# A change to a kernel

A Trainium2 kernel in raw Bass. Each change is traced through the code before it is run; then its result is given, and at the end why.

## The inputs

From the reference program:

~~~python
D_MODEL = 1024
BATCH = 1
SEQ = 256
DEPTH = 2
GRID_W = 64
CTX_LEN = 256
EPS = 1e-6
N_MOD = 6
HEAD_DIM = 64
N_Q_HEADS = 8
N_KV_HEADS = 2
Q_PER_KV = N_Q_HEADS // N_KV_HEADS
WINDOW = 128
ATTN_BLOCK = 128
BAND = 3 * ATTN_BLOCK
ROPE_BASE = 10000.0
FNET_GROUPS = 4
FNET_GROUP_DIM = 128
FNET_WIDTH = FNET_GROUPS * FNET_GROUP_DIM
HYENA_WIDTH = 512
HYENA_ORDER = 2
SHORT_CONV = 3
FILTER_EMB = 33
FILTER_BANDS = (FILTER_EMB - 1) // 2
FILTER_HIDDEN = 64
DECAY_TARGET = 1e-2
FAST_DECAY_PCT = 0.3
SLOW_DECAY_PCT = 1.5
ATTN_WIDTH = N_Q_HEADS * HEAD_DIM
KV_WIDTH = N_KV_HEADS * HEAD_DIM
N_BRANCHES = 3
Q_OFF = 0
K_OFF = Q_OFF + ATTN_WIDTH
V_OFF = K_OFF + KV_WIDTH
F_OFF = V_OFF + KV_WIDTH
H_OFF = F_OFF + FNET_WIDTH
G_OFF = H_OFF + (HYENA_ORDER + 1) * HYENA_WIDTH
IN_WIDTH = G_OFF + N_BRANCHES * D_MODEL
N_EXPERTS = 16
N_GROUPS = 4
EXPERTS_PER_GROUP = N_EXPERTS // N_GROUPS
TOP_K = 2
EXPERT_FF = 1024
EXPERT_BLOCK = 128
~~~

The reference program's inputs, by name, type and shape:

~~~text
x: float32 [1, 256, 1024]
c: float32 [1, 1024]
ctx: float32 [1, 256, 1024]
c_ctx: float32 [1024]
w_mod: float32 [2, 1024, 6144]
b_mod: float32 [2, 6144]
norm_mix: float32 [2, 1024]
norm_ffn: float32 [2, 1024]
w_in: float32 [2, 1024, 5888]
attn_sink: float32 [2, 8]
conv_w: float32 [2, 3, 1536]
conv_b: float32 [2, 1536]
filt_w1: float32 [2, 33, 64]
filt_b1: float32 [2, 64]
filt_freq: float32 [2, 64]
filt_w2: float32 [2, 64, 64]
filt_b2: float32 [2, 64]
filt_w3: float32 [2, 64, 2048]
hyena_bias: float32 [2, 2, 512]
w_branch_attn: float32 [2, 512, 1024]
w_branch_fnet: float32 [2, 512, 1024]
w_branch_hyena: float32 [2, 512, 1024]
w_out: float32 [2, 1024, 1024]
w_router: float32 [1024, 16]
b_router: float32 [16]
w_exp_gate: float32 [2, 16, 1024, 1024]
w_exp_up: float32 [2, 16, 1024, 1024]
w_exp_down: float32 [2, 16, 1024, 1024]
norm_final: float32 [1024]
~~~

## The kernel

This version passes the check below. Parts that the changes do not touch are left out, as marked.

~~~python
from contextlib import ExitStack
import concourse.bass as bass
from concourse import mybir
F32 = mybir.dt.float32
F32R = mybir.dt.float32r
I32 = mybir.dt.int32
ALU = mybir.AluOpType
ACT = mybir.ActivationFunctionType
AX = mybir.AxisListType
P = 128
D = 1024
KB = D // P
SEQ = 256
DEPTH = 2
HD = 64
# ... lines 16 to 20 left out
CH = 512
SLOT = KB * CH
HALF = SLOT // 2
N_RAW, N_SPLIT = 6, 3
PER_EXPERT = 12
PER_LAYER = PER_EXPERT * NE
# ... lines 27 to 38 left out
C_EXP = C_MASK + 2 * 512
C_END = C_EXP + 64
# ... lines 41 to 50 left out
        for half in range(2):
# ... lines 52 to 99 left out
        for half in range(2):
# ... lines 101 to 105 left out
        for half in range(2):
            job("act", "hT", l, 1, tb, half)
    for tb in T:
        job("act", "r", l, tb)
    job("dve", "cnt", l)
    return out
def filter_jobs(l, g):
# ... lines 113 to 124 stand in the diff
        jobs += [(n, "dve") for n in ([(kind, l, i)] if kind == "mod" else filter_jobs(l, i))]
    for l in range(DEPTH):
        jobs += plan_jobs(l)
    order = [n for n, _ in jobs]
    taker = dict(jobs)
    DONE = {n: i + 1 for i, n in enumerate(order)}
    TAKEN, seen = {}, {"act": 0, "dve": 0}
    for n in order:
        seen[taker[n]] += 1
        TAKEN[n] = seen[taker[n]]
# ... lines 135 to 137 left out
    mix = []
# ... lines 139 to 142 left out
    layer_start = []
    for l in range(DEPTH):
        layer_start.append(len(mix))
        last = tokens_of(l)[-1]
        for c in ("v", "x1", "x2", "q", "kv", "f"):
            mix.append((("in", l, c), w_in(l, c, 0, 256 if c == "kv" else CH), ("in", l, c, 3 if c == "kv" else last)))
        for br, (g, wb) in enumerate((("ga", "w_branch_attn"), ("gf", "w_branch_fnet"), ("gh", "w_branch_hyena"))):
            mix.append((("g", l, br, 0), w_in(l, g, 0, CH), ("g", l, br, 0, last)))
            mix.append((("g", l, br, 1), w_in(l, g, 1, CH), ("g", l, br, 1, last)))
            mix.append((("b", l, br), A[wb][l].rearrange("(k p) n -> p k n", p=P), ("b", l, br, 1, last)))
        for n in range(2):
            mix.append((("o", l, n), A["w_out"][l, :, n * CH:(n + 1) * CH].rearrange("(k p) n -> p k n", p=P),
                        ("o", l, n, last)))
    slot_at, loads, base_loads, n_mix = {}, [0] * N_RAW, [], 0
# ... lines 157 to 169 stand in the diff
        def sb(name, shape, dt=F32):
            return ctx.enter_context(nc.sbuf_tensor(name, shape, dt))
        def sem(name):
            return ctx.enter_context(nc.semaphore(name))
        bank = [ctx.enter_context(nc.psum_tensor(f"bank{i}", [P, 512], F32)) for i in range(8)]
# ... lines 175 to 184 left out
        const = sb("const", [P, C_END])
# ... lines 186 to 197 left out
        filt = lent(0, 2048).rearrange("p (d t n) -> p d t n", d=2, t=2)
        filt_pm = lent(2048, 2048).rearrange("p (d t n) -> p d t n", d=2, t=2)
        filt_abs = lent(4096, 2048).rearrange("p (d t n) -> p d t n", d=2, t=2)
# ... lines 201 to 206 left out
        hid = lent(11264, 1024).rearrange("p (i n) -> p i n", i=4)
# ... lines 208 to 219 left out
        A_bc = work[:, 0:2048].rearrange("p (s n) -> p s n", s=2)
        B_bc = work[:, 2048:4096].rearrange("p (s n) -> p s n", s=2)
# ... lines 222 to 226 left out
        PT = work[:, 2048:3072].rearrange("p (i k n) -> p i k n", i=2, k=4)
# ... lines 228 to 252 left out
        def parts(name, shape, at):
            return nc.alloc_sbuf_tensor_at(name, shape, F32R, offset=at)
# ... lines 255 to 259 left out
        xsT_lo = parts("xsT_lo", [P, 2, KB, P], work_at)
        final_w = mixed[:, 2048:3072]
        final_rows = mixed[:, 0:2048].rearrange("p (i n) -> p i n", i=2)
        m_hi = parts("m_hi", [P, 4, 2 * CH], ring_at + 4 * 2 * SLOT)
        m_lo = parts("m_lo", [P, 2 * SLOT], ring_at)
# ... lines 265 to 272 stand in the diff
        fcol = sb("fcol", [64, DEPTH, 3])
        stat = sb("stat", [P, 5, 4])
        att = sb("att", [P, 2, 6, NH])
        rt = mixed[:, 6144:7168].rearrange("p (i n) -> p i n", i=16)
        rt4 = sb("rt4", [P, 8, 16])
        rt1 = sb("rt1", [P, 8, 4])
        w_tok = sb("w_tok", [P, 2, 4])
        idx_tok = sb("idx_tok", [P, 2, 4], I32)
        tok_id = sb("tok_id", [P, 4], I32)
        idx_exp = sb("idx_exp", [P, NE], I32)
        idx_over = sb("idx_over", [P, 1], I32)
        zero_i = work[:, 7680:7680 + ROWS_PER_PART].bitcast(I32)
        most = sb("most", [P, 1], I32)
        pace = c_raw[:, 0, :]
        idx_beyond = c_act[:, 0:4, :].rearrange("p k s -> p (k s)").rearrange("p (i t) -> p i t", i=2).bitcast(I32)
        spec_dram = nc.dram_tensor("spec_dram", (DEPTH, P, 2 * 5 * HY), F32, kind="Internal").ap()
        x_dram = nc.dram_tensor("x_dram", (P * 2, D), F32, kind="Internal").ap()
        mod_dram = nc.dram_tensor("mod_dram", (DEPTH, 2, 6, D), F32, kind="Internal").ap()
        hp_dram = nc.dram_tensor("hp_dram", (DEPTH * 2, SEQ + 2, 3 * HY), F32, kind="Internal").ap()
        ys_dram = nc.dram_tensor("ys_dram", (P * NE, D), F32, kind="Internal").ap()
        ys_over = [nc.dram_tensor(f"ys_over{l}", (P * NE * OVER_BLOCKS[l], D), F32, kind="Internal").ap()
                   for l in range(DEPTH)]
        h2_of = [nc.dram_tensor(f"h2_dram{l}", (P * len(tokens_of(l)), D), F32, kind="Internal").ap() for l in range(DEPTH)]
        row_tok_of = [nc.dram_tensor(f"row_tok{l}", (P * ROWS_PER_PART, 1), I32, kind="Internal").ap()
                      for l in range(DEPTH)]
# ... lines 298 to 304 stand in the diff
        dve_step = sem("dve_step")
        act_step = sem("act_step")
        mod_stored = sem("mod_stored")
        zero_ready = sem("zero_ready")
        zero_stored = sem("zero_stored")
        ab_loaded = sem("ab_loaded")
# ... lines 311 to 317 left out
        sin_in = sem("sin_in")
        spec_stored = sem("spec_stored")
        spec_loaded = sem("spec_loaded")
        x_loaded = sem("x_loaded")
        x_stored = sem("x_stored")
        split_hi = sem("split_hi")
        split_lo = sem("split_lo")
        split_used = sem("split_used")
        hT_high = sem("hT_high")
        mT_high = sem("mT_high")
        sin_out = sem("sin_out")
        abs_ready = sem("abs_ready")
# ... lines 330 to 352 left out
        lo_done = sem("lo_done")
# ... lines 354 to 366 left out
        out_stored = sem("out_stored")
        over = [{n: sem(f"over{l}_{n}") for n in ("w", "idx", "xs", "xt", "xe", "gu", "s", "h", "ht", "he", "d", "ys",
                                                  "st", "got", "pace")} for l in range(DEPTH)]
        ctx.enter_context(nc.allow_non_contiguous_dma(reason="small vectors laid along the partitions"))
# ... lines 371 to 377 stand in the diff
                return w[l, e, :, n * CH:(n + 1) * CH].rearrange("(k p) n -> p k n", p=P)
            return w[l, bass.ds(e, 1), :, n * CH:(n + 1) * CH].rearrange("o (k p) n -> p (o k) n", p=P)
        def slot(s, cols=CH):
            return ring[:, s * SLOT:s * SLOT + KB * cols].rearrange("p (k n) -> p k n", k=KB)
# ... lines 382 to 386 left out
        def quarter(key, q):
            cols = 256 if key[0] == "in" and key[2] == "kv" else CH
            at = slot_at[key][0] * SLOT + q * 2 * cols
            return slice(at, at + 2 * cols), 2 * cols
# ... lines 391 to 400 left out
        def position(e, p):
            if isinstance(e, int) and e == 0:
                return p
            return (p + 2 - (8 if isinstance(e, int) and e == NE else 0)) % N_RAW
        def turns(e):
# ... lines 406 to 416 stand in the diff
                for b in range(2):
# ... lines 418 to 423 stand in the diff
                    .then_inc(convw_loaded, 16)
                for tb in T:
                    if i >= 2:
                        sp.wait_ge(conv_done, i - 1)
# ... lines 428 to 431 left out
                    i += 1
            n = 0
            for l in range(DEPTH):
                until = layer_start[l + 1] if l + 1 < DEPTH else len(mix)
# ... lines 436 to 455 stand in the diff
                        sp.wait_ge(lo_done, ready_at(e, p) + (l * PER_LAYER - N_RAW))
                    sp.dma_start(raw(i), quarter_w(l, EXPERT_W[p // 4], e if p < 8 else e - 1, p % 4))\
                        .then_inc(slot_loaded[i], 16)
                def turn(e):
                    for p in range(turns(e)):
                        load(e, p)
                turn(0)
                turn(1)
                with sp.Fori(2, NE) as e:
# ... lines 465 to 472 stand in the diff
                with sp.If(busiest > P):
                    sp.wait_ge(w_used, (l + 1) * PER_LAYER)
                    def load_all(e, done):
                        if done is not None:
                            sp.wait_ge(o["d"], done)
                        for c, (name, half) in enumerate(EXPERT_CHUNKS):
                            sp.dma_start(slot(c), expert_w(l, name, e, half)).then_inc(o["w"], 16)
# ... lines 480 to 486 left out
                    sp.wait_ge(o["d"], NE * OVER_BLOCKS[l])
            sp.wait_ge(final_ready, 1)
            sp.dma_start(out[0, 0:P, :], final_rows[:, 0, :]).then_inc(out_stored, 16)
            sp.wait_ge(final_ready, 2)
            sp.dma_start(out[0, P:2 * P, :], final_rows[:, 1, :]).then_inc(out_stored, 16)
# ... lines 492 to 500 stand in the diff
                (norm_rows[:, :, 1, :], A["norm_ffn"].partition_broadcast(2)),
                (wr[:, :, :], A["w_router"].rearrange("(k p) e -> p k e", p=P)),
                (br_bc[:, :], A["b_router"].partition_broadcast(P)),
                (sink[:, :, :], A["attn_sink"].partition_broadcast(P)),
                (tok_id[:, :], A["k_tok"]),
                (fcol[:, :, 0], A["filt_b1"].rearrange("l h -> h l")),
            ]
            for dst, src in small:
                pool.dma_start(dst, src).then_inc(small_loaded, 16)
            pool.dma_start(fcol[:, :, 1], A["filt_freq"].rearrange("l h -> h l")).then_inc(filt_loaded, 16)
            pool.dma_start(fcol[:, :, 2], A["filt_b2"].rearrange("l h -> h l")).then_inc(filt_loaded, 16)
# ... lines 512 to 519 left out
            for l in range(DEPTH):
                if l > 0:
                    pool.wait_ge(dve_took, TAKEN[("f3", l - 1, 1, 1, 1)])
                for dst, src in ((w1, A["filt_w1"][l]), (w2, A["filt_w2"][l]), (w3, A["filt_w3"][l]),
                                 (feats, A["k_feats"]), (decay, A["k_decay"].rearrange("p (i n) -> p i n", i=3))):
                    pool.dma_start(dst, src).then_inc(filt_loaded, 16)
                for o in range(2):
# ... lines 527 to 544 stand in the diff
                pool.wait_ge(mm_done, DONE[("fy", l, len(T) // 2 - 1, 3)])
                pool.dma_start(hy_bias, A["hyena_bias"][l].partition_broadcast(P)).then_inc(bias_loaded, 16)
                pool.wait_ge(y_ready, 2 * (T_BEFORE[l] + len(T)))
                pool.dma_start(G_bc, rows_of(l, 2)).then_inc(g_loaded, 16)
                pool.wait_ge(mm_done, DONE[("c", l, 1, len(T) // 2 - 1, 1)])
                pool.dma_start(B_bc, rows_of(l, 3)).then_inc(ab_loaded, 16)
                pool.dma_start(A_bc, rows_of(l, 4)).then_inc(ab_loaded, 16)
                pool.wait_ge(mm_done, DONE[("g", l, 2, 1, T[-1])])
                x_src = A["x"][0] if l == 0 else x_dram
                pool.dma_start(x[:, 0:2, :], x_src.rearrange("(t p) n -> p t n", p=P)).then_inc(x_loaded, 16)
                if len(T) > 2:
                    pool.dma_start(x[:, 2:4, :], A["ctx"][0].rearrange("(t p) n -> p t n", p=P)).then_inc(x_loaded, 16)
                pool.wait_ge(dve_took, TAKEN[("o", l, 1, T[-1])])
                pool.dma_start(G_bc, rows_of(l, 5)).then_inc(g_loaded, 16)
# ... lines 559 to 590 left out
                with pool.If(busiest > P):
                    nc.gpsimd.tensor_tensor(pace, pace, pace, ALU.subtract).then_inc(o["pace"], 1)
                    with pool.Fori(0, OVER_BLOCKS[l]) as b:
                        with pool.Fori(0, NE) as e:
# ... lines 595 to 597 left out
                            pool.wait_ge(o["pace"], k * 2 + 1)
                            nc.gpsimd.tensor_tensor(pace, pace, pace, ALU.subtract).then_inc(o["pace"], 1)
# ... lines 600 to 603 left out
                            pool.wait_ge(o["pace"], k * 2 + 2)
                            nc.gpsimd.tensor_tensor(pace, pace, pace, ALU.subtract).then_inc(o["pace"], 1)
# ... lines 606 to 608 left out
                    pool.wait_ge(o["pace"], 2 * m_over + 1)
# ... lines 610 to 622 left out
                nc.gpsimd.tensor_tensor(pace, pace, pace, ALU.subtract).then_inc(got_ready, 1)
# ... lines 624 to 629 left out
            pool.dma_start(final_w, A["norm_final"].partition_broadcast(P)).then_inc(final_loaded, 16)
            pool.wait_ge(final_loaded, 16)
        @block.scalar
        def _(act):
            took = [0]
            def take(name):
                assert taker[name] == "act" and TAKEN[name] == took[0] + 1, name
# ... lines 637 to 655 stand in the diff
            def split_high(key):
# ... lines 657 to 664 stand in the diff
                            act.wait_ge(mm_done, DONE[SPLIT[c - 1][1]])
                    cols, n = quarter(key, q)
                    nc.scalar.activation(m_hi[:, q, 0:n], ring[:, cols], ACT.Copy).then_inc(split_hi, 1)
                    yield
            def high_parts(l, tb, half, name, out_sem):
                act.wait_ge(mm_done, DONE[name])
                b = bank[(DONE[name] - 1) % 8]
                nc.scalar.activation(hT_hi[:, 4 * half:4 * half + 4, tb * P:(tb + 1) * P],
                                     b[:, :].rearrange("p (k n) -> p k n", k=4), ACT.Copy).then_inc(out_sem, 1)
            def transposed(l, ph, tbs):
                for tb in tbs:
                    for half in range(2):
                        b = take(("hT", l, ph, tb, half))
# ... lines 678 to 691 stand in the diff
                i = 3 * T_BEFORE[l]
                for c, name in enumerate(("v", "x1", "x2")):
                    ahead = split_high(("in", l, ("x1", "x2", "q")[c]))
                    for _ in range(3):
                        next(ahead)
                    for k, tb in enumerate(T):
# ... lines 698 to 702 left out
                        nc.scalar.activation(hstage[:, i % 2, :], b[:, :], ACT.Copy).then_inc(act_took, 1)
# ... lines 704 to 711 left out
                ahead = split_high(("g", l, 0, 0))
                for _ in range(3):
                    next(ahead)
                for k, tb in enumerate(T):
# ... lines 716 to 718 left out
                    nc.scalar.activation(frow[:, tb, :], b[:, :], ACT.Copy).then_inc(act_took, 1)
                for tb in range(4):
                    b = take(("kT", l, tb))
                    nc.scalar.activation(kT[:, tb * P:(tb + 1) * P], b[:, 0:P], ACT.Copy).then_inc(act_took, 1)
                for tb in T:
                    b = take(("qT", l, tb))
                    nc.scalar.activation(qT[:, :, tb * P:(tb + 1) * P], b[:, :].rearrange("p (j n) -> p j n", j=4),
                                         ACT.Copy).then_inc(act_took, 1)
                for s in range(len(T) // 2):
                    for g in range(5):
                        if g < 4:
                            b = take(("fp", l, s, g))
                            nc.scalar.activation(pq[:, g % 2, :], b[:, :], ACT.Copy).then_inc(act_took, 1)
# ... lines 732 to 737 left out
                for i in range(len(heads) + 3):
                    if i < len(heads):
# ... lines 740 to 742 left out
                        if i >= 2:
                            act.wait_ge(mm_done, DONE[("pt", l, *heads[i - 2])])
# ... lines 745 to 873 left out
                if l + 1 < DEPTH:
                    act.wait_ge(lo_done, (l + 1) * PER_LAYER)
# ... lines 876 to 879 left out
        def _(dve):
            steps = [0]
            took = [0]
            def link(ins):
                steps[0] += 1
                ins.then_inc(dve_step, 1)
                dve.wait_ge(dve_step, steps[0])
            def take(name):
                assert taker[name] == "dve" and TAKEN[name] == took[0] + 1, name
                took[0] += 1
                dve.wait_ge(mm_done, DONE[name])
# ... lines 891 to 897 stand in the diff
                TT(row, take_row[0:2, :], row, ALU.add).then_inc(dve_took, 1)
                dve.wait_ge(dve_took, took[0])
                if c in (2, 3, 8, 9):
                    link(nc.vector.scalar_tensor_tensor(out=row, in0=row, scalar=1.0,
                                                        in1=norm_rows[:, l, c // 6, (c % 2) * CH:(c % 2 + 1) * CH],
                                                        op0=ALU.add, op1=ALU.mult))
            def hidden_layer(l, n):
# ... lines 905 to 916 left out
                nc.vector.tensor_scalar(h0, h0, PI, -PI, ALU.min, ALU.max).then_inc(sin_in, 1)
                dve.wait_ge(sin_out, 2 * l + n + 1)
            def taps(l, o):
                if o or l:
                    dve.wait_ge(abs_ready, 8 * l + 4 * o)
                    dve.wait_ge(mm_done, DONE[("fk", l - 1 + o, 1 - o, 4)])
# ... lines 923 to 928 left out
                for tt in range(2):
                    link(TT(filt_pm[:, 0, tt, :], filt[:, 0, tt, :], filt[:, 1, tt, :], ALU.add))
                    ins = TT(filt_pm[:, 1, tt, :], filt[:, 0, tt, :], filt[:, 1, tt, :], ALU.subtract)
                    link(ins) if tt == 0 else ins.then_inc(pm_ready, 1)
# ... lines 933 to 944 left out
            def filter_step(l, g):
                if g < 2:
                    hidden_layer(l, g)
                elif g == 2:
                    taps(l, 0)
                elif g in (3, 5):
                    tap_norm(l, g // 4)
                elif g == 4:
                    tap_spectra(l, 0)
# ... lines 954 to 961 stand in the diff
                    link(nc.vector.tensor_tensor_reduce(hrow[:, k % 2, :], x[:, tb, :], x[:, tb, :], 1.0, 0.0,
                                                        ALU.mult, ALU.add, stat[:, 0, k:k + 1]))
                nc.vector.tensor_scalar(stat[:, 1, 0:nt], stat[:, 0, 0:nt], 1.0 / D, EPS, ALU.mult, ALU.add)\
                    .then_inc(var_ready, 1)
                dve.wait_ge(root_ready, ph + 1)
                link(nc.vector.reciprocal(stat[:, 3, 0:nt], stat[:, 2, 0:nt]))
                link(TT(stat[:, 4, 0:nt], stat[:, 3, 0:nt], stat[:, 3, 0:nt], ALU.mult))
                link(TT(stat[:, 4, 0:nt], stat[:, 4, 0:nt], stat[:, 1, 0:nt], ALU.mult))
                link(nc.vector.tensor_scalar(stat[:, 4, 0:nt], stat[:, 4, 0:nt], -0.5, 1.5, ALU.mult, ALU.add))
                link(TT(stat[:, 3, 0:nt], stat[:, 3, 0:nt], stat[:, 4, 0:nt], ALU.mult))
            def split_low(key):
                for q in range(4):
                    dve.wait_ge(split_hi, 4 * SPLIT_NO[key] + q + 1)
# ... lines 975 to 980 stand in the diff
                TT(lo[:, tb, 4 * half:4 * half + 4, :], b[:, :].rearrange("p (k n) -> p k n", k=4),
                   hT_hi[:, 4 * half:4 * half + 4, tb * P:(tb + 1) * P].bitcast(F32), ALU.subtract).then_inc(dve_took, 1)
            def low_rows(l, tb):
                if l and tb < 2:
                    dve.wait_ge(x_stored, 16 * (tb + 1))
                for half in range(2):
# ... lines 987 to 993 stand in the diff
                        dve.wait_ge(mm_done, DONE[("hT", l, p, tbs[k - 2], 1)])
                        if p == 1:
                            dve.wait_ge(h2_stored[k % 2], 16 * (T_BEFORE[l] // 2 + k // 2))
                    link(nc.vector.scalar_tensor_tensor(out=hrow[:, k % 2, :], in0=x[:, tb, :], scalar=stat[:, 3, k:k + 1],
                                                        in1=A_bc[:, tb // 2, :], op0=ALU.mult, op1=ALU.mult))
                    TT(hrow[:, k % 2, :], hrow[:, k % 2, :], B_bc[:, tb // 2, :], ALU.add).then_inc(rows_ready, 1)
# ... lines 1000 to 1004 left out
            def rotate(src, tb, nh, j, dst):
# ... lines 1006 to 1011 left out
                TT(t0, src.rearrange("p (h d) -> p h d", h=nh), cos, ALU.mult).then_inc(dve_step, 1)
# ... lines 1013 to 1017 left out
                if nh == NH:
                    a = rope_tmp[:, 0, :].rearrange("p (g j d) -> p g j d", g=2, j=4)
                    b2 = rope_tmp[:, 1, :].rearrange("p (g j d) -> p g j d", g=2, j=4)
# ... lines 1021 to 1029 stand in the diff
                def convolve(c, key):
                    i = 3 * T_BEFORE[l] + c * nt
                    low = split_low(key)
                    dve.wait_ge(convw_loaded, 32 * (3 * l + c + 1))
# ... lines 1034 to 1053 left out
                for k, tb in enumerate(T):
                    b = take(("in", l, "q", tb))
                    if k == 0:
                        dve.wait_ge(mm_done, DONE[("hT", l, 0, 3, 1)])
# ... lines 1058 to 1149 left out
                for br in range(3):
                    for _ in split_low(("g", l, br, 1)):
                        pass
                    for n in range(2):
# ... lines 1154 to 1156 left out
                        for tb in T:
# ... lines 1158 to 1168 left out
                            ins = TT(m, m, merge_tmp, ALU.add)
# ... lines 1170 to 1290 left out
                def low_of(bk, hi, lo, half, par, made, out_sem, v):
                    dve.wait_ge(made, v)
                    part = slice(4 * half, 4 * half + 4)
# ... lines 1294 to 1362 left out
        def _(pe):
            at = [0]
            def begin(*name):
                i = at[0]
                assert order[i] == name, (order[i], name)
                if i >= 8:
                    old = order[i - 8]
                    pe.wait_ge(act_took if taker[old] == "act" else dve_took, TAKEN[old])
                at[0] += 1
                return bank[i % 8]
            def mm(o, a, b, first, last):
# ... lines 1374 to 1393 stand in the diff
                    for tt in range(2):
                        b = begin("f3", l, o, d, tt)
                        mm(b[:, :], hid[0:64, 3, tt * P:(tt + 1) * P],
                           w3[:, (2 * o + d) * HY:(2 * o + d + 1) * HY], True, True).then_inc(mm_done, 1)
            def tap_norm(l, o):
                pe.wait_ge(abs_ready, 8 * l + 4 * o + 4)
                b = begin("fn", l, o)
                for i in range(4):
                    ins = mm(b[:, :], ones, filt_abs[:, i // 2, i % 2, :], i == 0, i == 3)
                ins.then_inc(mm_done, 1)
            def tap_spectra(l, o):
                pe.wait_ge(pm_ready, 2 * l + o + 1)
                for k, (blk, sign) in enumerate(((FR0, 0), (FR1, 0), (FIZ, 1), (FI1, 1), (FRN, 0))):
                    b = begin("fk", l, o, k)
                    for tt in range(2):
                        ins = mm(b[:, :], dft[:, tt, blk, :], filt_pm[:, sign, tt, :], tt == 0, tt == 1)
                    ins.then_inc(mm_done, 1)
            def filter_step(l, g):
                if g == 0:
                    pe.wait_ge(filt_loaded, 16 * (7 + 5 * l))
                    b = begin("fl", l, 1)
                    mm(b[0:64, 0:SEQ], w1, feats, True, True).then_inc(mm_done, 1)
                elif g == 1:
                    pe.wait_ge(sin_out, 2 * l + 1)
                    b = begin("fl", l, 2)
                    mm(b[0:64, 0:SEQ], w2, hid[0:64, 2, :], True, True).then_inc(mm_done, 1)
# ... lines 1420 to 1425 stand in the diff
                    taps(l, 1)
                else:
# ... lines 1428 to 1433 stand in the diff
                Lb = NE * l
                def turn_rows(p, tbs):
                    for k, tb in enumerate(tbs):
                        pe.wait_ge(rows_ready, ROWS_AT[l, p] + k + 1)
# ... lines 1438 to 1440 left out
                def part_products(b, lo, tb, key, q, last):
                    cols, n = quarter(key, q)
                    c = n // 2
                    for k in range(2):
                        kk = 2 * q + k
                        th, tl = hT_hi[:, kk, tb * P:(tb + 1) * P], lo[:, tb, kk, :]
                        wh = m_hi[:, q, k * c:(k + 1) * c]
# ... lines 1448 to 1450 left out
                        ins = mm(b[:, 0:c], tl, wh, False, kk == KB - 1)
                    if q == 3:
                        ins.then_inc(mm_done, 1)
                    elif last:
                        ins.then_inc(split_used, 1)
                def project(key, names, tbs, lo=hT_lo, ready=None):
                    n0 = 4 * SPLIT_NO[key]
                    if ready is None:
                        banks = [begin(*n) for n in names]
                        for q in range(4):
                            pe.wait_ge(split_lo, n0 + q + 1)
# ... lines 1462 to 1464 left out
                    for name, tb in zip(names, tbs):
                        pe.wait_ge(dve_took, TAKEN[ready(tb)])
                        b = begin(*name)
                        for q in range(4):
                            pe.wait_ge(split_lo, n0 + q + 1)
                            part_products(b, lo, tb, key, q, tb == tbs[-1])
                turn_rows(0, range(4))
                for c in ("v", "x1", "x2", "q", "kv", "f"):
                    tbs = range(4) if c == "kv" else T
                    if c == "x1":
                        pe.wait_ge(dve_took, TAKEN[("hT", l, 0, 3, 1)])
                    project(("in", l, c), [("in", l, c, tb) for tb in tbs], tbs,
                            ready=(lambda tb: ("hT", l, 0, tb, 1)) if c == "v" else None)
                for tb in range(4):
                    pe.wait_ge(dve_took, TAKEN[("in", l, "kv", tb)])
                    b = begin("kT", l, tb)
                    turn(b, krow[:, tb, :], 1).then_inc(mm_done, 1)
                for tb in T:
                    pe.wait_ge(dve_took, TAKEN[("in", l, "q", tb)])
# ... lines 1484 to 1487 left out
                for s in range(nt // 2):
                    for g in range(5):
                        if g < 4:
                            b = begin("fp", l, s, g)
                            for tt in range(2):
                                ins = mm(b[:, :], frow[:, 2 * s + tt, g * P:(g + 1) * P],
                                         four[:, tt * 512:(tt + 1) * 512], tt == 0, tt == 1)
                            ins.then_inc(mm_done, 1)
                        if g > 0:
                            pe.wait_ge(act_took, TAKEN[("fp", l, s, g - 1)])
                            b = begin("fy", l, s, g - 1)
                            for j in range(2):
                                ins = mm(b[:, 0:SEQ], four[:, 1024 + j * P:1024 + (j + 1) * P],
# ... lines 1501 to 1509 left out
                for i in range(len(heads) + 3):
# ... lines 1511 to 1522 left out
                    if i >= 3:
# ... lines 1524 to 1528 left out
                        for n, k in enumerate(kb):
                            ins = mm(b[:, 0:HD], PT[:, (i - 3) % 2, n, :], vrow[:, k, g * HD:(g + 1) * HD], n == 0,
# ... lines 1531 to 1536 left out
                for o in range(2):
                    for s in range(nt // 2):
                        if o:
                            pe.wait_ge(y_ready, 2 * T_BEFORE[l] + 2 * (s + 1))
                        for blk in (FR0, FI0, FR1, FI1):
                            b = begin("u", l, o, s, blk)
                            for tt in range(2):
                                ins = mm(b[:, :], dft[:, tt, blk, :], z[:, 2 * s + tt, 0, :], tt == 0, tt == 1)
                            ins.then_inc(mm_done, 1)
                    for s in range(nt // 2):
                        pe.wait_ge(spec_ready, 2 * T_BEFORE[l] + 2 * (o * (nt // 2) + s + 1))
                        for tt in range(2):
                            b = begin("c", l, o, s, tt)
                            for k in range(4):
                                ins = mm(b[:, :], inv[:, k, tt * P:(tt + 1) * P], Yspec[:, s, k, :], k == 0, k == 3)
# ... lines 1552 to 1557 left out
                for br in range(3):
# ... lines 1559 to 1562 left out
                    for n in range(2):
                        for tb in T:
                            b = begin("b", l, br, n, tb)
                            for k in range(4):
                                ins = mm(b[:, :], branch_T[br][:, k, tb * P:(tb + 1) * P], wb[:, k, n * CH:(n + 1) * CH],
# ... lines 1568 to 1578 left out
                for tb in T:
                    pe.wait_ge(act_took, TAKEN[("hT", l, 1, tb, 1)])
                    b = begin("r", l, tb)
                    for k in range(KB):
                        ins = mm(b[:, 0:NE], hT[:, k, tb * P:(tb + 1) * P], wr[:, k, :], k == 0, k == KB - 1)
# ... lines 1584 to 1590 left out
                for k in range(nt):
                    ins = mm(b[:, 64:64 + NE], ones, sel[:, k, :], k == 0, k == nt - 1)
# ... lines 1593 to 1605 left out
                def turn_rows_of(dst, src):
                    s4 = src.rearrange("p (q i k) -> p q k i", q=2, k=2)
                    for j in range(4):
                        ins = nc.tensor.transpose(dst[:, j * P:(j + 1) * P], s4[:, j // 2, j % 2, :], ident)
                    return ins
                def product(bk, hi, lo, e, p, par):
                    pe.wait_ge(lo_done, ready_at(e, p) + Wb)
                    i = position(e, p) % N_SPLIT
                    for k in range(2):
                        kk = 2 * (p % 4) + k
# ... lines 1616 to 1620 left out
                        for n in range(2):
                            cols = slice(k * D + n * CH, k * D + (n + 1) * CH)
                            ins = mm(bk[n][:, :], lo[:, par, kk, :], w_hi[:, i, cols], False, p % 4 == 3 and k == 1)
# ... lines 1624 to 1690 left out
def _constants():
# ... lines 1692 to 1695 left out
    const = np.zeros((128, C_END), f32)
# ... lines 1697 to 1720 left out
    for half, pos in ((0, t // 64), (1, t % 64)):
# ... lines 1722 to 1730 left out
    const[:, C_EXP:C_END] = np.tile(np.arange(16), 4)[None]
# ... lines 1732 to 1739 left out
    tt = pos / f32(255)
# ... lines 1741 to 1770 left out
~~~

## The check

Each version is built for the chip and then run in the instruction-level simulator with its race detector on. The run must end, and the outputs must be finite and agree with the reference within bounds. A version can fail by a data race, a semaphore race, a deadlock, NaN or inf, wrong values, a read of memory that it has not written, or a refusal by the build. The simulator fills memory that was never written with NaN and refuses most reads of bytes that still belong to an earlier tile.

## Change 1, to the kernel above

~~~diff
--- before.py
+++ after.py
@@ -113,12 +113,13 @@
     taps = [[("f3", l, o, d, tt) for d in range(2) for tt in range(2)] for o in range(2)]
     spec = [[("fk", l, o, b) for b in range(5)] for o in range(2)]
     return [[("fl", l, 1)], [("fl", l, 2)], taps[0], [("fn", l, 0)], spec[0] + taps[1], [("fn", l, 1)], spec[1]][g]
+FILTER_AFTER = [1, 2, 3, 5, 6, 8, 9]
 OPENING = []
 for _l in range(DEPTH):
     for _c in range(12):
         OPENING.append(("mod", _l, _c))
-        if 1 <= _c <= 7:
-            OPENING.append(("filter", _l, _c - 1))
+        if _c in FILTER_AFTER:
+            OPENING.append(("filter", _l, FILTER_AFTER.index(_c)))
 def hybrid_kernel(nc, A, out):
     jobs = []
     for kind, l, i in OPENING:
@@ -157,13 +158,14 @@
     for l in range(DEPTH):
         until = layer_start[l + 1] if l + 1 < DEPTH else len(mix)
         for key, _, _ in mix[n_mix:until]:
-            s = n_mix % 3 if key[0] == "mod" else (n_mix - layer_start[l]) % 2
+            s = n_mix % 2 if key[0] == "mod" else (n_mix - layer_start[l]) % 2
             loads[2 * s] += 1
+            loads[2 * s + 1] += 1
             slot_at[key] = (s, 16 * loads[2 * s])
             n_mix += 1
         base_loads.append(list(loads))
         loads = [x + PER_LAYER // N_RAW for x in loads]
-    SPLIT = [(key, last) for key, _, last in mix if key[0] in ("in", "g", "o")]
+    SPLIT = [(key, last) for key, _, last in mix if key[0] in ("mod", "in", "g", "o")]
     SPLIT_NO = {key: i for i, (key, _) in enumerate(SPLIT)}
     ctx = ExitStack()
     with ctx:
@@ -265,8 +267,12 @@
         hT_hi = parts("hT_hi", [P, KB, 512], hT_at)
         hT_lo = parts("hT_lo", [P, 4, KB, P], x_at)
         mT_lo = parts("mT_lo", [P, 4, KB, P], ring_at + 4 * M)
+        c_raw_at = -(-nc.sbuf_base // 32) * 32
         c_raw = sb("c_raw", [P, KB, 2])
+        c_act_at = -(-nc.sbuf_base // 32) * 32
         c_act = sb("c_act", [P, KB, 2])
+        c_hi = parts("c_hi", [P, KB, 2], c_raw_at)
+        c_lo = parts("c_lo", [P, KB, 2], c_act_at)
         wr = sb("wr", [P, KB, NE])
         br_bc = sb("br_bc", [P, NE])
         sink = sb("sink", [P, DEPTH, NH])
@@ -298,7 +304,9 @@
         slot_loaded = [sem(f"slot_loaded{i}") for i in range(6)]
         const_loaded = sem("const_loaded")
         small_loaded = sem("small_loaded")
+        c_loaded = sem("c_loaded")
         c_ready = sem("c_ready")
+        c_low = sem("c_low")
         mm_done = sem("mm_done")
         act_took = sem("act_took")
         dve_took = sem("dve_took")
@@ -371,7 +379,7 @@
         block = ctx.enter_context(nc.Block())
         T_BEFORE = [0, 4]
         ROWS_AT = {(0, 0): 0, (0, 1): 4, (1, 0): 8, (1, 1): 12}
-        N_SMALL = 16 * 11
+        N_SMALL = 16 * 9
         def expert_w(l, name, e, n):
             w = A[name]
             if isinstance(e, int):
@@ -406,11 +414,10 @@
             return 8 if isinstance(e, int) and e == 0 else PER_EXPERT
         @block.sync
         def _(sp):
-            sp.dma_start(const[:, :], A["k_const"]).then_inc(const_loaded, 16)
-            owner = [None] * 3
-            def wait_slot(s):
-                if owner[s] is not None:
-                    sp.wait_ge(owner[s][0], owner[s][1])
+            owner = [None] * N_RAW
+            def wait_place(i):
+                if owner[i] is not None:
+                    sp.wait_ge(owner[i][0], owner[i][1])
             def conv_loads(l, c):
                 T = tokens_of(l)
                 i = 3 * T_BEFORE[l] + c * len(T)
@@ -418,6 +425,8 @@
                     sp.wait_ge(hp_stored[b], 16 * (i + len(T)) // 2)
                 if c > 0:
                     sp.wait_ge(conv_done, i)
+                elif l == 0:
+                    sp.wait_ge(mod_stored, 16 * DEPTH)
                 sp.dma_start(conv_w[:, 0:3, :], A["conv_w"][l, :, c * HY:(c + 1) * HY].partition_broadcast(P))\
                     .then_inc(convw_loaded, 16)
                 sp.dma_start(conv_w[:, 3, :], A["conv_b"][l, c * HY:(c + 1) * HY].partition_broadcast(P))\
@@ -436,20 +445,27 @@
                 while n < until:
                     key, src, last = mix[n]
                     s = slot_at[key][0]
-                    wait_slot(s)
                     if key[0] == "b":
                         dst = ring[:, s * SLOT:(s + 1) * SLOT].rearrange("p (k n) -> p k n", k=4)
                     else:
                         dst = slot(s, src.shape[-1])
-                    sp.dma_start(dst, src).then_inc(slot_loaded[2 * s], 16)
-                    owner[s] = (mm_done, DONE[last])
+                    k2 = src.shape[1] // 2
+                    for half in range(2):
+                        wait_place(2 * s + half)
+                        part = slice(half * k2, (half + 1) * k2)
+                        sp.dma_start(dst[:, part, :], src[:, part, :]).then_inc(slot_loaded[2 * s + half], 16)
+                        owner[2 * s + half] = (mm_done, DONE[last])
+                    if key in SPLIT_NO and src.shape[-1] == CH:
+                        owner[2 * s] = (split_used, 3 * SPLIT_NO[key] + 2)
+                    if n == 1:
+                        sp.dma_start(const[:, :], A["k_const"]).then_inc(const_loaded, 16)
                     n += 1
                     if key[0] == "in" and key[2] in ("x2", "q", "kv"):
                         conv_loads(key[1], ("x2", "q", "kv").index(key[2]))
                 def load(e, p):
                     i = position(e, p) % N_RAW
                     if isinstance(e, int) and e == 0 and p < N_RAW:
-                        wait_slot(i // 2)
+                        wait_place(i)
                         if i // 2 == 2:
                             sp.wait_ge(mm_done, DONE[("o", l, 1, tokens_of(l)[-1])])
                     else:
@@ -465,8 +481,8 @@
                     turn(e)
                 for p in range(8, PER_EXPERT):
                     load(NE, p)
-                for s in range(3):
-                    owner[s] = (lo_done, (l + 1) * PER_LAYER - N_RAW + 2 * s + 2)
+                for i in range(N_RAW):
+                    owner[i] = (lo_done, (l + 1) * PER_LAYER - N_RAW + i + 1)
                 o = over[l]
                 sp.wait_ge(idx_ready, 2 * l + 2)
                 busiest = sp.value_load(most[0:1, 0:1], min_val=0, max_val=512)
@@ -492,9 +508,9 @@
             sp.wait_ge(out_stored, 32)
         @block.gpsimd
         def _(pool):
+            def rows_of(l, j):
+                return mod_dram[l, :, j, :].partition_broadcast(P)
             small = [
-                (c_raw[:, :, 0], A["c"].rearrange("o (k p) -> p (o k)", p=P)),
-                (c_raw[:, :, 1], A["c_ctx"].rearrange("(k p) -> p k", p=P)),
                 (mod_rows[0], A["b_mod"][0].partition_broadcast(2)),
                 (mod_rows[1], A["b_mod"][1].partition_broadcast(2)),
                 (norm_rows[:, :, 0, :], A["norm_mix"].partition_broadcast(2)),
@@ -527,18 +543,21 @@
                     pool.wait_ge(dve_took, TAKEN[("fk", l, o, 4)])
                     pool.dma_start(spec_dram[l, :, o * 5 * HY:(o + 1) * 5 * HY],
                                    spectra[:, o, :, :].rearrange("p b n -> p (b n)")).then_inc(spec_stored, 16)
+                if l == DEPTH - 1:
+                    pool.dma_start(x[:, 0:2, :], A["x"][0].rearrange("(t p) n -> p t n", p=P)).then_inc(x_loaded, 16)
+                    pool.dma_start(x[:, 2:4, :], A["ctx"][0].rearrange("(t p) n -> p t n", p=P)).then_inc(x_loaded, 16)
                 pool.wait_ge(dve_took, TAKEN[("mod", l, 11)])
                 pool.dma_start(mod_dram[l].rearrange("s j n -> s (j n)"), mod_rows[l]).then_inc(mod_stored, 16)
                 pool.wait_ge(mod_stored, 16 * (l + 1))
-            pool.dma_start(x[:, 0:2, :], A["x"][0].rearrange("(t p) n -> p t n", p=P)).then_inc(x_loaded, 16)
-            pool.dma_start(x[:, 2:4, :], A["ctx"][0].rearrange("(t p) n -> p t n", p=P)).then_inc(x_loaded, 16)
-            def rows_of(l, j):
-                return mod_dram[l, :, j, :].partition_broadcast(P)
+                if l == 0:
+                    pool.dma_start(B_bc, rows_of(0, 0)).then_inc(ab_loaded, 16)
+                    pool.dma_start(A_bc, rows_of(0, 1)).then_inc(ab_loaded, 16)
             for l in range(DEPTH):
                 T = tokens_of(l)
                 Lb = NE * l
-                pool.dma_start(B_bc, rows_of(l, 0)).then_inc(ab_loaded, 16)
-                pool.dma_start(A_bc, rows_of(l, 1)).then_inc(ab_loaded, 16)
+                if l > 0:
+                    pool.dma_start(B_bc, rows_of(l, 0)).then_inc(ab_loaded, 16)
+                    pool.dma_start(A_bc, rows_of(l, 1)).then_inc(ab_loaded, 16)
                 pool.wait_ge(conv_done, 3 * (T_BEFORE[l] + len(T)))
                 pool.dma_start(four, A["k_four"]).then_inc(four_loaded, 16)
                 pool.dma_start(spectra.rearrange("p o b n -> p (o b n)"), spec_dram[l]).then_inc(spec_loaded, 16)
@@ -637,19 +656,12 @@
                 took[0] += 1
                 act.wait_ge(mm_done, DONE[name])
                 return bank[(DONE[name] - 1) % 8]
-            act.wait_ge(small_loaded, N_SMALL)
+            act.dma_start(c_raw[:, :, 0], A["c"].rearrange("o (k p) -> p (o k)", p=P)).then_inc(c_loaded, 16)
+            act.dma_start(c_raw[:, :, 1], A["c_ctx"].rearrange("(k p) -> p k", p=P)).then_inc(c_loaded, 16)
+            act.wait_ge(c_loaded, 32)
             nc.scalar.activation(c_act[:, :, :], c_raw[:, :, :], ACT.Silu).then_inc(c_ready, 1)
-            for l in range(DEPTH):
-                for n in range(2):
-                    act.wait_ge(sin_in, 2 * l + n + 1)
-                    nc.scalar.activation(hid[0:64, 2 + n, :], hid[0:64, 0, :], ACT.Sin).then_inc(sin_out, 1)
-                for o in range(2):
-                    if o:
-                        act.wait_ge(mm_done, DONE[("fn", l, 0)])
-                    for d in range(2):
-                        for tt in range(2):
-                            act.wait_ge(dve_took, TAKEN[("f3", l, o, d, tt)])
-                            nc.scalar.activation(filt_abs[:, d, tt, :], filt[:, d, tt, :], ACT.Abs).then_inc(abs_ready, 1)
+            act.wait_ge(c_ready, 1)
+            nc.scalar.activation(c_hi[:, :, :], c_act[:, :, :], ACT.Copy).then_inc(c_ready, 1)
             def root(ph, nt):
                 act.wait_ge(var_ready, ph + 1)
                 nc.scalar.activation(stat[:, 2, 0:nt], stat[:, 1, 0:nt], ACT.Sqrt).then_inc(root_ready, 1)
@@ -657,8 +669,8 @@
                 c = SPLIT_NO[key]
                 s, v = slot_at[key]
                 for q in range(4):
-                    act.wait_ge(slot_loaded[2 * s], v)
-                    if c and SPLIT[c - 1][0][1] == key[1]:
+                    act.wait_ge(slot_loaded[2 * s + q // 2], v)
+                    if c:
                         if q < 3:
                             act.wait_ge(split_used, 3 * (c - 1) + q + 1)
                         else:
@@ -678,14 +690,35 @@
                         nc.scalar.activation(hT[:, 4 * half:4 * half + 4, tb * P:(tb + 1) * P],
                                              b[:, :].rearrange("p (k n) -> p k n", k=4), ACT.Copy)\
                             .then_inc(act_took, 1)
+            def filter_step(l, g):
+                if g < 2:
+                    act.wait_ge(sin_in, 2 * l + g + 1)
+                    nc.scalar.activation(hid[0:64, 2 + g, :], hid[0:64, 0, :], ACT.Sin).then_inc(sin_out, 1)
+                if g in (2, 4):
+                    o = g // 4
+                    if o:
+                        act.wait_ge(mm_done, DONE[("fn", l, 0)])
+                    for d in range(2):
+                        for tt in range(2):
+                            act.wait_ge(dve_took, TAKEN[("f3", l, o, d, tt)])
+                            nc.scalar.activation(filt_abs[:, d, tt, :], filt[:, d, tt, :], ACT.Abs).then_inc(abs_ready, 1)
+            for _ in split_high(("mod", 0, 0)):
+                pass
+            for kind, l, i in OPENING:
+                if kind == "filter":
+                    filter_step(l, i)
+                elif (l, i) == (DEPTH - 1, 11):
+                    root(0, 4)
+                    for _ in split_high(("in", 0, "v")):
+                        pass
+                else:
+                    for _ in split_high(("mod", l, i + 1) if i < 11 else ("mod", l + 1, 0)):
+                        pass
             for l in range(DEPTH):
                 T = tokens_of(l)
                 Lb = NE * l
-                if l == 0:
-                    act.wait_ge(mm_done, DONE[("mod", DEPTH - 1, 11)])
-                    for _ in split_high(("in", l, "v")):
-                        pass
-                root(2 * l, 4)
+                if l:
+                    root(2 * l, 4)
                 for tb in range(4):
                     for half in range(2):
                         high_parts(l, tb, half, ("hT", l, 0, tb, half), hT_high)
@@ -891,7 +924,8 @@
                 return bank[(DONE[name] - 1) % 8]
             def TT(o, a, b, op):
                 return nc.vector.tensor_tensor(o, a, b, op)
-            dve.wait_ge(small_loaded, N_SMALL)
+            dve.wait_ge(c_ready, 2)
+            TT(c_lo[:, :, :], c_act[:, :, :], c_hi[:, :, :].bitcast(F32), ALU.subtract).then_inc(c_low, 1)
             def modulation(l, c):
                 take_row = take(("mod", l, c))
                 row = mod_rows[l][:, c * CH:(c + 1) * CH]
@@ -954,8 +988,6 @@
                     taps(l, 1)
                 else:
                     tap_spectra(l, 1)
-            for kind, l, i in OPENING:
-                modulation(l, i) if kind == "mod" else filter_step(l, i)
             def inverse_rms(ph, tbs):
                 nt = len(tbs)
                 for k, tb in enumerate(tbs):
@@ -975,6 +1007,22 @@
                     cols, n = quarter(key, q)
                     TT(m_lo[:, cols], ring[:, cols], m_hi[:, q, 0:n].bitcast(F32), ALU.subtract).then_inc(split_lo, 1)
                     yield
+            for _ in split_low(("mod", 0, 0)):
+                pass
+            dve.wait_ge(small_loaded, N_SMALL)
+            for kind, l, i in OPENING:
+                if kind == "filter":
+                    filter_step(l, i)
+                    continue
+                if (l, i) == (DEPTH - 1, 11):
+                    dve.wait_ge(x_loaded, 32)
+                    inverse_rms(0, range(4))
+                    ahead = ("in", 0, "v")
+                else:
+                    ahead = ("mod", l, i + 1) if i < 11 else ("mod", l + 1, 0)
+                for _ in split_low(ahead):
+                    pass
+                modulation(l, i)
             def low_parts(l, tb, half, name, lo, in_sem, v):
                 b = take(name)
                 dve.wait_ge(in_sem, v)
@@ -987,7 +1035,8 @@
                     low_parts(l, tb, half, ("hT", l, 0, tb, half), hT_lo, hT_high, 8 * l + 2 * tb + half + 1)
             def norm(l, p, tbs):
                 ph = 2 * l + p
-                inverse_rms(ph, tbs)
+                if ph:
+                    inverse_rms(ph, tbs)
                 dve.wait_ge(ab_loaded, 32 * (ph + 1))
                 for k, tb in enumerate(tbs):
                     if k >= 2:
@@ -1021,9 +1070,6 @@
                     return TT(dst.rearrange("p (j g d) -> p g j d", g=2, j=4), a, b2, ALU.add)
                 return TT(dst, rope_tmp[:, 0, 0:w], rope_tmp[:, 1, 0:w], ALU.add)
             dve.wait_ge(const_loaded, 16)
-            for _ in split_low(("in", 0, "v")):
-                pass
-            dve.wait_ge(x_loaded, 32)
             for l in range(DEPTH):
                 T = tokens_of(l)
                 nt = len(T)
@@ -1374,20 +1420,30 @@
                 return nc.tensor.matmul(o, a, b, start=first, stop=last)
             def wait_chunk(key):
                 s, v = slot_at[key]
-                pe.wait_ge(slot_loaded[2 * s], v)
+                for half in range(2):
+                    pe.wait_ge(slot_loaded[2 * s + half], v)
                 return s
             def turn(dst, src, n):
                 for j in range(n):
                     ins = nc.tensor.transpose(dst[:, j * P:(j + 1) * P], src[:, j * P:(j + 1) * P], ident)
                 return ins
-            pe.wait_ge(const_loaded, 16)
-            pe.wait_ge(c_ready, 1)
+            pe.wait_ge(c_low, 1)
             def modulation(l, c):
-                w = slot(wait_chunk(("mod", l, c)))
-                b = begin("mod", l, c)
-                for k in range(KB):
-                    ins = mm(b[0:2, :], c_act[:, k, :], w[:, k, :], k == 0, k == KB - 1)
-                ins.then_inc(mm_done, 1)
+                key = ("mod", l, c)
+                b = begin(*key)
+                for q in range(4):
+                    pe.wait_ge(split_lo, 4 * SPLIT_NO[key] + q + 1)
+                    at, _ = quarter(key, q)
+                    for k in range(2):
+                        kk = 2 * q + k
+                        wh = m_hi[:, q, k * CH:(k + 1) * CH]
+                        mm(b[0:2, :], c_hi[:, kk, :], wh, kk == 0, False)
+                        mm(b[0:2, :], c_hi[:, kk, :], m_lo[:, at.start + k * CH:at.start + (k + 1) * CH], False, False)
+                        ins = mm(b[0:2, :], c_lo[:, kk, :], wh, False, kk == KB - 1)
+                    if q < 3:
+                        ins.then_inc(split_used, 1)
+                    else:
+                        ins.then_inc(mm_done, 1)
             def taps(l, o):
                 pe.wait_ge(sin_out, 2 * l + 2)
                 for d in range(2):
@@ -1420,6 +1476,8 @@
                 elif g == 2:
                     taps(l, 0)
                 elif g in (3, 5):
+                    if l == 0 and g == 3:
+                        pe.wait_ge(const_loaded, 16)
                     tap_norm(l, g // 4)
                 elif g == 4:
                     tap_spectra(l, 0)
@@ -1428,6 +1486,7 @@
                     tap_spectra(l, 1)
             for kind, l, i in OPENING:
                 modulation(l, i) if kind == "mod" else filter_step(l, i)
+            pe.wait_ge(small_loaded, N_SMALL)
             for l in range(DEPTH):
                 T = tokens_of(l)
                 nt = len(T)
~~~

### Trace

1. The hunks, in order.
- FILTER_AFTER moves the seven filter groups behind mod chunks 1, 2, 3, 5, 6, 8, 9.
- Slot map: mod uses n_mix % 2, both halves of a slot count loads, and SPLIT gains the mod keys.
- c_hi and c_lo are F32R tensors placed at c_raw_at and c_act_at.
- New semaphores c_loaded and c_low; N_SMALL drops from 176 to 144.
- sync: owner per half slot, wait_place, two half loads per chunk, const load after n == 1, conv_loads waits on mod_stored.
- gpsimd: two small loads leave, rows_of moves up, x loads and the layer 0 A/B loads move earlier.
- scalar: c loads, Silu, Copy to c_hi, split_high and filter_step interleaved, root(0, 4) inside the opening.
- vector: c_lo, split_low ahead of each modulation, inverse_rms(0) early.
- tensor: three products per k for mod, const wait at filter group 3, small_loaded wait after the opening.

2. Small loads. Two leave the list. The old value 16 * 11 covered the list, so nine remain: mod_rows twice, norm_rows twice, wr, br_bc, sink, tok_id, fcol. That is 9, and 16 * 9 = 144. The count agrees.

3. Aliases. c_raw_at is nc.sbuf_base rounded up to 32, then sb("c_raw") allocates. A [P, 8, 2] F32 tensor takes 64 bytes, so c_hi exactly overlays c_raw if the allocator rounds to 32; the same form with `-(-...//32)*32` places c_lo over c_act. Whether the earlier parts use the same form is in left-out lines. c_hi overwrites c_raw after Silu read it: `act.wait_ge(c_ready, 1)` orders this. c_lo overwrites c_act in place: DVE reads c_act and c_hi elementwise at the same addresses, after c_ready 2. In-place with equal element positions is sound. Later users: pace is c_raw[:, 0, :] and idx_beyond uses c_act[:, 0:4, :]; both belong to the MoE phase, long after the mod matmuls. Pace computes pace - pace, and c_hi's bytes are finite.

4. Slots. Mod has 24 chunks, so n_mix % 2 gives slots 0 and 1, and layer_start[0] = 24 makes in v start at slot 0. Last mod key n=23 uses slot 1. Alternation holds. m_hi lies at ring_at + 4*2*SLOT, which is slot 2, and m_lo at ring_at covers 2*SLOT elements. At which bytes does m_lo lie? `parts("m_lo", [P, 2 * SLOT], ring_at)` is slots 0 and 1 itself, so low parts overwrite the raw weights in place. Mod in slot 2 would have collided with m_hi; the new map avoids this. m_hi is 4*1024 elements = SLOT, exactly slot 2.

5. Load counts. Before, loads[2s] alone counted and experts took loads from base_loads. Now both parities count per chunk, with slot_loaded[2s+half] incremented once each. slot_at holds 16*loads[2s]; both halves have equal counts if they start equal. Layer 1 adds PER_LAYER // 6 = 32 to each: equal. Slots 4 and 5 get nothing from mix; base_loads holds that. The b keys call wait_chunk, which waits for both halves. Their src is "(k p) n -> p k n" with k=4, so k2=2, and dst k=4: each half covers two k of 1024, half a slot. For CH, k2=4, 4*512=HALF. For kv, cols 256: half is 1024 elements, all of it within the first HALF of the slot.

6. kv is therefore a case where half 1 of the load lies in place 2s's bytes. Is the wait right? Before the kv load, owner[2s] and owner[2s+1] both guard; wait_place(2s) is followed by half 0, then wait_place(2s+1), then half 1 at elements 1024..2047. Those bytes belong to place 2s, whose owner was waited for by half 0 on the same queue. The early owner is (split_used, 3*SPLIT_NO+2), set after quarters 0 and 1, which cover elements 0..2047. Both kv halves lie there. The next chunk after kv: owners are both DONE[last], since width is not CH. Closed.

7. Early owner. PE increments split_used on quarter q at the last tb only, q<3, so 3*no + 2 means quarter 1 of this key is consumed. For mod, `if q < 3: ins.then_inc(split_used, 1)` gives the same 3 per key. For project's banks form (ready None), all tbs are served per q. For in v with ready, quarter q marks at tbs[-1]. Raw half 0 is m_lo half 0; DVE's reads precede split_lo and hence the PE. ACT's read of raw precedes split_hi. The chain covers all. Keys after mod that lie in SPLIT_NO are in, g and o; 24 mod + 6 + 6 + 2 per layer. The expert phase uses lo_done and position in raw places; owner[i] for experts is per place: (l+1)*192 - 6 + i + 1. Old form gave 2s+2, the later of two places. Positions p at expert NE: (p+2-8) % 6 for p=8..11 gives 2,3,4,5. At e=NE-1, positions (p+2)%6 for p up to 11: p=10,11 give 0 and 1. Load order ends with ...0,1,2,3,4,5, so place i is the (192-6+i+1)th load. Agrees, provided lo_done counts loads in order; ready_at is left out.

8. Does the expert's first load for layer l wait properly? position(0,p)=p for p<6, wait_place(p). Last o keys: o0 at slot x, o1 at the other. An early split_used owner on place 2s covers raw and low bytes. Does an expert place i occupy bytes i*HALF? raw(i) is left out, but sizes agree. mT_lo lies at ring_at + 4*M; M is left out. Expert 0's old wait on slot s was DONE; now place 0 or 2 may be released at quarter 1 of the o chunk while PE still reads quarters 2 and 3, in the other half. Could anything else in the slot's first half be live? Only m_lo quarter bytes 0..2047, consumed.

9. split_high condition. It now waits on split_used for `if c:` across layers: at layer 1's first key, c-1 is ("o", 0, 1), whose split_used increments exist. Its q=3 wait is DONE of the last. m_hi was reused by experts as slot 2 in between; `act.wait_ge(lo_done, (l + 1) * PER_LAYER)` stands at layer end. Closed. At ("mod",0,0), c=0, no wait: m_hi is free initially. SPLIT[c-1][1] for mod is the mix's last field in left-out lines, asserted as mod's own job by the key form.

10. Opening order. OPENING per layer: mod0, mod1, filter0, mod2, filter1, mod3, filter2, mod4, mod5, filter3, mod6, filter4, mod7, mod8, filter5, mod9, filter6, mod10, mod11. DVE at mod i first performs split_low of i+1, then modulation i. ACT at mod i does split_high of i+1, which needs split_used of chunk i and, for q=3, mm_done of chunk i. PE for chunk i needs split_lo of i, done earlier, and its bank: begin waits on the taker of the job 8 back. Does DVE wait on something PE cannot give? For split_low(i+1) it waits split_hi(i+1), which waits PE mod i complete; PE mod i begins after filter groups before it, and bank i-8 taken by DVE. Group 4 has 5 + 4 = 9 jobs, all taken by DVE in filter_step before the next mod. DVE takes each job as it goes, so the eighth-old job, being older than mod i, is already taken when DVE waits. Closed.

11. ACT at filter 4: waits DONE fn 0, then f3 takes; DVE's group 4 is tap_spectra then taps(l, 1). DVE taps waits abs_ready 8l+4, from ACT group 2, and `fk l-1+o,1-o,4`. ACT group 2 precedes. At DVE group 3, tap_norm needs mm of fn, PE needs abs_ready 8l+4 from ACT group 2; ACT group 2 then goes to mod 4's split. Closed. Layer 1 group 2, o=0: ACT writes filt_abs after f3(1,0) took; DVE's takes follow PE's fn(0,1), earlier on PE's in-order queue. Closed by that chain.

12. Last mod. DVE: `dve.wait_ge(x_loaded, 32)`, inverse_rms(0), then split_low in v, then modulation (1,11). ACT: root(0,4) waits var_ready 1, then split_high in v. gpsimd issues x loads at l=1 after the wait on fk(1,1,4), which precedes mod 11's take, so no cycle. mod_stored 16 for layer 0 has passed. x memory: hT_lo is placed at x_at! hT_lo is written by low_rows after. inverse_rms reads x also into hrow. Do x's bytes overlap filter buffers? x at x_at and spectra or lent areas are left out; before, x loads came after the same fk wait plus mod_stored. Only mod_rows' lifetime differs: mod_rows is read by the later mod_dram store and written by modulation(1, 11). The mod_rows and norm_rows definitions are in left-out lines, as are hrow's.

13. A_bc and B_bc for layer 0 are loaded after mod_stored(0), at work[:, 0:4096], while layer 1 filters run. Does lent live in work? `zero_i = work[:, 7680:...]`, `PT = work[...]`, and lent is left out. xsT_lo is at work_at. Its base cannot be settled: filt is lent(0, 2048), hid is lent(11264, 1024), so lent spans at least 12288 elements, more than work's visible 7680 plus rows. Nothing printed puts lent in work. The conv_loads wait on mod_stored 32 suggests conv_w shares with mod_rows, and it is protected.

14. Const load. It moved to after n==1; readers: PE ones at group 3 of layer 0 waits const_loaded. First uses before that: w1, w2, w3, feats and decay come from filt_loaded. DVE waits const_loaded only before the layer loop. Does the tap work on DVE read const? tap_norm and taps bodies are left out; decay is loaded by gpsimd, and fk banks follow PE's const wait. ACT's Sin and Abs use no const. PE f3 uses hid and w3.

15. small_loaded. ACT no longer waits it: ACT reads none of the small tiles in the opening; sink use is later and follows DVE results transitively. DVE waits 144 before fcol and mod_rows. PE waits after the opening, for wr. Matmul with M=2 and F32R operands writes b[0:2]; c_hi [P,2] stationary, wh moving 512: legal. ACT Copy to F32R output rounds, c_lo F32R output on DVE likewise.

16. stat: inverse_rms early writes stat, held until norm(0,0), which skips it for ph 0. The link and var_ready counts stay. root_ready 1 awaits. ACT order root before split in v, DVE the same order. No other stat user sits between. The riskiest accesses are the half-slot release by split_used, closed by `3 * SPLIT_NO[key] + 2` after quarter 1, and the early A_bc load over possibly shared bytes, not contradicted in print. The forecast is a pass.

Verdict before the run: it passes the check (chance of passing: 72 in 100).

### Result

The version read memory that it had not written, or went out of bounds.

~~~text
RuntimeError: Attempt to read data for sbuf tensor c_raw (id: 23) accessed memory that's potentially conflicting with
  - c_hi_60 (line 256, 
~~~

## Trying a fix

The message, cut after `line 256, `, refuses a read through `c_raw` because `c_hi_60` has a claim on its bytes. `c_hi` is placed at `c_raw_at` over all 64 bytes per partition. Silu reads `c_raw` before the Copy writes `c_hi`, so that read is sound. The only other printed reader is `pace`, which is `c_raw[:, 0, :]`: `tensor_tensor(pace, pace, pace, ALU.subtract)` reads it after `c_hi` took the bytes. Step 3 cleared this use because the values are finite, but ownership decides. The added `c_hi` overlay set it off. A repair must write `pace` through `c_raw` after the last `c_hi` matmul and before its first read. One memset after the opening serves every printed use. `idx_beyond` over `c_lo` is likely written before it is read, in left-out lines.

~~~diff
--- before.py
+++ after.py
@@ -553,4 +553,6 @@
                     pool.dma_start(B_bc, rows_of(0, 0)).then_inc(ab_loaded, 16)
                     pool.dma_start(A_bc, rows_of(0, 1)).then_inc(ab_loaded, 16)
+            nc.gpsimd.memset(pace, 0.0).then_inc(c_low, 1)
+            pool.wait_ge(c_low, 2)
             for l in range(DEPTH):
                 T = tokens_of(l)
~~~

The memset follows Pool's wait for `("mod", 1, 11)` in `dve_took`, hence every matmul that reads `c_hi`, and gives the bytes back to `c_raw`. Pool waits for `c_low` to reach 2, so later `pace` reads see the write. PE's wait for 1 precedes that second increment through `mm_done` and `dve_took`. The semaphore count and space stay unchanged. The remaining risk is a later fault that this stop hid, perhaps in left-out uses of `idx_beyond` or in shared areas. Chance of passing: 72 in 100.

The patched version passed the check.

The run bears out the cause: a write under the name `c_raw` gives the bytes of `pace` back to it, and the refusal is gone. The memset only quiets the check: the old words were finite, so `pace - pace` gives zero with or without it, and no printed line uses them as data. The try's "must" is too strong: bytes of its own for `c_hi` would also end the shared claim, if there is room for them; that was not tried. The patched version was not run on a chip. The whole change stays; the price is one Pool instruction and one wait before the second layer loop. What the first try says of the writing of `idx_beyond` was a guess at left-out lines, and no run tested it alone.

## Why change 1 failed

The rule comes from the check's own statement: most reads of bytes that still belong to an earlier tile are refused, whatever order or finite value protects them. Before the change no other printed name wrote the bytes of `c_raw`. A chip keeps no owner for bytes: it would subtract the old words into a value that no printed line uses as data. Only the checker objects.

The trace in hindsight. Step 3 went wrong. It named the exact access, "pace is c_raw[:, 0, :]", and closed it with "long after the mod matmuls" and "c_hi's bytes are finite". That tested the order and the value, and assumed that the name did not count. The question left unasked was whether a write under the name `c_raw` comes between the Copy and the first `pace` read. Step 16 carries the mistake on: it calls the half-slot release and the early `A_bc` load the riskiest accesses and forecasts a pass, without the alias that stopped the run.

`idx_beyond`, dismissed in the same sentence, has the same form over `c_act` and `c_lo`. It stands unchanged in the patched version, which passed; its deciding first use is in lines left out, likely a write.

To carry over. When a change lays a new named tensor over an old one, list every alias and later use of the old name and check that the bytes of each read were written under that name after the new tensor's last write to them; an order that protects the values does not satisfy this checker.
